# A change to a kernel

A Trainium2 kernel in raw Bass. Each change is traced through the code before it is run; then its result is given, and at the end why.

## The inputs

From the reference program:

~~~python
D_MODEL = 1024
BATCH = 1
SEQ = 256
DEPTH = 2
CHUNK = 64
Q_BLOCK = 128
HEAD_DIM = 64
N_GROUP_HEADS = 4
N_GROUPS = 4
D_MIX = N_GROUPS * N_GROUP_HEADS * HEAD_DIM
EPS = 1e-6
A_HEADS = N_GROUP_HEADS
A_Q_LORA = 192
A_KV_LORA = 128
A_NOPE = 64
A_ROPE = 32
A_V = HEAD_DIM
ROPE_BASE = 10000.0
B_HEADS = N_GROUP_HEADS
B_HALF = HEAD_DIM // 2
B_V = HEAD_DIM
C_HEADS = N_GROUP_HEADS
C_PREV_CHUNKS = 8
C_REL_CLIP = 128
D_HEADS = N_GROUP_HEADS
D_KV_HEADS = 2
D_WINDOW = 128
D_PREV_CHUNKS = D_WINDOW // CHUNK - 1
T5_BUCKETS = 32
T5_MAX_DIST = 128
T5_HEADS = B_HEADS + D_HEADS
PEER_HEADS = 8
PEER_N_KEYS = 128
PEER_EXPERTS = PEER_N_KEYS * PEER_N_KEYS
PEER_D_KEY = 256
PEER_TOPK = 16
PEER_BLOCK = 128
A_COLS = A_Q_LORA + A_KV_LORA + A_ROPE
B_COLS = 3 * B_HEADS * HEAD_DIM
C_COLS = 3 * C_HEADS * HEAD_DIM
D_COLS = D_HEADS * HEAD_DIM + 2 * D_KV_HEADS * HEAD_DIM
P_IN = A_COLS + B_COLS + C_COLS + D_COLS
kernel_name = "hybrid_parallel_heads_peer_encoder"
def setup_inputs(seed: int = 0) -> dict:
    key = jax.random.key(seed)
    ks = jax.random.split(key, 24)
    def nrm(k, shape, scale):
        return jax.random.normal(k, shape, F32) * scale
    def gain(k, shape):
        return 1.0 + 0.02 * jax.random.normal(k, shape, F32)
    return {
        "x": nrm(ks[0], (BATCH, SEQ, D_MODEL), 1.0),
        "norm_mix": gain(ks[1], (DEPTH, D_MODEL)),
        "w_in": nrm(ks[2], (DEPTH, D_MODEL, P_IN), D_MODEL ** -0.5),
        "mla_q_norm": gain(ks[3], (DEPTH, A_Q_LORA)),
        "mla_kv_norm": gain(ks[4], (DEPTH, A_KV_LORA)),
        "w_uq": nrm(ks[5], (DEPTH, A_Q_LORA, A_HEADS * (A_NOPE + A_ROPE)), A_Q_LORA ** -0.5),
        "w_ukv": nrm(ks[6], (DEPTH, A_KV_LORA, A_HEADS * (A_NOPE + A_V)), A_KV_LORA ** -0.5),
        "qkn_a": gain(ks[7], (DEPTH, 2, A_NOPE + A_ROPE)),
        "qkn_b": gain(ks[8], (DEPTH, 2, B_HALF)),
        "diff_lambda": nrm(ks[9], (DEPTH, 4, B_HALF), 0.1),
        "qkn_c": gain(ks[10], (DEPTH, 2, HEAD_DIM)),
        "relpos_c": nrm(ks[11], (DEPTH, C_HEADS, 2 * C_REL_CLIP + 1), 0.1),
        "qkn_d": gain(ks[12], (DEPTH, 2, HEAD_DIM)),
        "sinks_d": nrm(ks[13], (DEPTH, D_HEADS), 0.5),
        "t5_bias": nrm(ks[14], (T5_BUCKETS, T5_HEADS), 0.1),
        "norm_out": gain(ks[15], (DEPTH, D_MIX)),
        "w_out": nrm(ks[16], (DEPTH, D_MIX, D_MODEL), D_MIX ** -0.5),
        "norm_ffn": gain(ks[17], (DEPTH, D_MODEL)),
        "peer_wq": nrm(ks[18], (DEPTH, D_MODEL, PEER_HEADS * PEER_D_KEY), D_MODEL ** -0.5),
        "peer_keys": nrm(ks[19], (DEPTH, PEER_HEADS, 2, PEER_N_KEYS, PEER_D_KEY // 2), (PEER_D_KEY // 2) ** -0.5),
        "peer_u": nrm(ks[20], (DEPTH, PEER_EXPERTS, D_MODEL), D_MODEL ** -0.5),
        "peer_v": nrm(ks[21], (DEPTH, PEER_EXPERTS, D_MODEL), PEER_HEADS ** -0.5),
    }
def setup_inputs(seed=0):
    import zlib
    import numpy as np
    out = dict(_drawn_inputs(seed))
    spreads = {}
    factors = {'mla_q_norm': 3.414, 'qkn_b': 2.897, 'qkn_d': 3.008, 'sinks_d': 64.0}
    for name, (base, spread) in spreads.items():
        noise = np.random.default_rng([zlib.crc32(name.encode()), seed]).standard_normal(out[name].shape)
        drawn = base * np.exp(spread * noise) if base else spread * noise
        out[name] = __import__('jax').numpy.asarray(drawn.astype(out[name].dtype))
    for name, factor in factors.items():
        out[name] = (out[name] * factor).astype(out[name].dtype)
    return out
~~~

## The kernel

This version passes the check below. Parts that the changes do not touch are left out, as marked.

~~~python
from contextlib import ExitStack
import math
import numpy as np
import concourse.bass as bass
from concourse import mybir
F32 = mybir.dt.float32
F32R = mybir.dt.float32r
U32 = mybir.dt.uint32
ALU = mybir.AluOpType
ACT = mybir.ActivationFunctionType
X = mybir.AxisListType.X
P = 128
D = 1024
SEQ = 256
NT = SEQ // P
KD = D // P
DEPTH = 2
EPS = 1e-6
NEG = -1e30
HEADS = 16
HD = 64
Q_LORA, KV_LORA, NOPE, ROPE = 192, 128, 64, 32
AQK = NOPE + ROPE
A0, B0, C0, D0, P_IN = 0, 352, 1120, 1888, 2400
KR0 = Q_LORA + KV_LORA
# ... lines 26 to 32 stand in the diff
QUAD = 4
# ... lines 34 to 38 left out
FIRST = [sum(TOPK // (c + 1) for c in range(a)) for a in range(TOPK)]
# ... lines 40 to 42 left out
KORDER = (0, 2, 1, 3, 4, 6, 5, 7)
GT = 4
HK = KD // 2 * P
NSMALL = 24 + 9 + 2 * AQK + P + 4 + 2
# ... lines 47 to 55 left out
def constants():
    c = {}
    c["ident"] = np.eye(P, dtype=np.float32)
    c["iota"] = np.tile(np.arange(P, dtype=np.float32), (P, 1))
    half = ROPE // 2
    inv = np.float32(10000.0) ** (-np.arange(half, dtype=np.float32) / np.float32(half))
# ... lines 62 to 69 stand in the diff
        m[64 * (h // 2):64 * (h // 2) + 64, 12 + h] = 1
# ... lines 71 to 74 left out
    c["rank"] = np.tile(np.concatenate([FIRST[1:], np.diff(FIRST)]).astype(np.float32), (P, 1))
    return {k: np.ascontiguousarray(v, dtype=np.float32) for k, v in c.items()}
def lay_out(inputs):
    a = {name: np.asarray(inputs[name]) for name in _INS}
    out = {"x": a["x"].reshape(NT, P, D)}
    col = lambda name, l: a[name][l].reshape(-1, P).T
# ... lines 81 to 106 left out
    for c, (c0, n, _) in enumerate(CHUNKS):
# ... lines 108 to 117 left out
def over(ap, axis, n):
    a = ap.unsqueeze(axis)
    shape = list(a.shape)
    shape[axis] = n
    return a.broadcast_to(shape)
def build(nc, t, out):
    ctx = ExitStack()
    with ctx:
        ctx.enter_context(nc.allow_non_contiguous_dma(reason="gains laid one to a partition"))
        def sb(name, shape, dt=F32):
            return ctx.enter_context(nc.sbuf_tensor(name, shape, dt))
# ... lines 129 to 133 left out
        wh, wl = sb("wh", [P, 2, KD * P], F32R), sb("wl", [P, 2, KD * P], F32R)
        gh, gl = sb("gh", [P, 2, SEQ], F32R), sb("gl", [P, 2, SEQ], F32R)
# ... lines 136 to 142 stand in the diff
        small = sb("small", [P, NSMALL])
        gain = small[:, 0:24].rearrange("p (u k) -> p u k", u=3)
        gcol = small[:, 24:33]
        rows_sb = small[:, 33:33 + 2 * AQK + P]
        sink, lam_init = small[:, NSMALL - 6:NSMALL - 2], small[:, NSMALL - 2:]
        rsx = sb("rsx", [P, NT, 1])
        gqm = sb("gqm", [P, 16])
# ... lines 150 to 152 left out
        lamt = sb("lamt", [P, 8])
        sx = sb("sx", [P, 2, NT])
        ss, ms, rs = sb("ss", [P, NT, NSTAT]), sb("ms", [P, NT, NSTAT]), sb("rs", [P, NT, NSTAT])
# ... lines 156 to 160 left out
        hsq = lists[:, :, :].rearrange("p (b a) n -> p b (a n)", b=2)
# ... lines 162 to 164 left out
        ps = ctx.enter_context(nc.psum_tensor("ps", [P, 8, 512], F32))
# ... lines 166 to 172 left out
        qt = part(6144, 20 * SEQ).rearrange("p (u t) -> p u t", u=20)
        kt = part(11264, 9 * SEQ).rearrange("p (u t) -> p u t", u=9)
        qka = part(4096, NT * 8 * AQK).rearrange("p (t h d) -> p t h d", t=NT, h=8)
        va = part(5632, NT * 256).rearrange("p (t n) -> p t n", t=NT)
# ... lines 177 to 181 left out
        qsq = part(2048, NT * 8 * AQK).rearrange("p (t h d) -> p t h d", t=NT, h=8)
# ... lines 183 to 196 left out
        wuq = nat[0:AQK, 2, 0:2 * 384].rearrange("p (c n) -> p c n", c=2)
        wukv = nat[:, 3, 0:512]
        cqt = nat[:, 0, 0:3 * SEQ].rearrange("p (u t) -> p u t", u=3)
# ... lines 200 to 205 left out
        same_b = ab[:, 1024:2048].rearrange("p (n m) -> p n m", m=TOPK)
# ... lines 207 to 212 stand in the diff
        s_const, s_ident, s_x = sem("const_in"), sem("ident_in"), [sem(f"x_in{tt}") for tt in range(NT)]
        pre_small, pre_key = ([sem(f"{n}_in{l}") for l in range(DEPTH)] for n in ("small", "key"))
        pre_win = [[sem(f"win{c}_in{l}") for c in range(NWC)] for l in range(DEPTH)]
# ... lines 216 to 223 left out
        ld_bias, ld_up, ld_wout, rms_ready = (S(n) for n in ("ld_bias", "ld_up", "ld_wout", "rms_ready"))
# ... lines 225 to 231 stand in the diff
         wq_high, wq_rest, high_ready, high_used, rest_ready, prod_done, act_stored,
# ... lines 233 to 239 stand in the diff
            "wq_high wq_rest high_ready high_used rest_ready prod_done act_stored "
# ... lines 241 to 263 left out
        NG = len(groups)
# ... lines 265 to 267 left out
            def step(self, ins):
                ins.then_inc(self.s, 1)
                self.n = self.n + 1
                self.eng.wait_ge(self.s, self.n)
# ... lines 272 to 287 left out
        NPI = NWC * KD
        wh4, wl4 = (w[:, :, :].rearrange("p a (b n) -> p (a b) n", b=2) for w in (wh, wl))
# ... lines 290 to 295 stand in the diff
            with nc.Block() as block:
                @block.sync
                def _(sp):
# ... lines 299 to 304 left out
                    if l == 0:
                        sp.dma_start(x[:, 0, :], t["x"][0]).then_inc(s_x[0], 16)
                        sp.dma_start(ident[:, :], t["ident"]).then_inc(s_ident, 16)
# ... lines 308 to 314 stand in the diff
                    sp.dma_start(wuq.rearrange("p c n -> p (c n)"), t["w_uq"][l]).then_inc(ld_up, 16)
                    sp.dma_start(wukv, t["w_ukv"][l]).then_inc(ld_up, 16)
# ... lines 317 to 322 left out
                    sp.wait_ge(w_used, NPI)
                    sp.dma_start(wout.rearrange("p k n -> p (k n)"), t["w_out"][l]).then_inc(ld_wout, 16)
                    sp.wait_ge(heads_ready, NT)
                    for c in range(4):
                        if c == 3:
                            sp.wait_ge(w_used, len(pieces))
# ... lines 329 to 376 left out
                def _(pool):
# ... lines 378 to 395 left out
                    def rest_u(q, s):
                        pool.wait_ge(prod_done, q * QUAD + (s + 1))
                        for half in range(2):
                            c = slice(half * HK, half * HK + HK)
                            pool.wait_ge(high_ready, q * (2 * QUAD) + (2 * s + half + 1))
                            nc.gpsimd.tensor_tensor(wl[:, s % 2, c], nat[:, s, c], wh[:, s % 2, c].bitcast(F32), ALU.subtract).then_inc(rest_pool, 1)
# ... lines 402 to 405 left out
                def _(pe):
                    def tr(dst, src):
                        return nc.tensor.transpose(dst, src, ident[:, :])
                    def mm(dst, a, b, first, last):
                        return nc.tensor.matmul(dst, a, b, start=first, stop=last)
                    if l == 0:
                        pe.wait_ge(s_ident, 16)
                    def transposed(src, wait, done):
# ... lines 414 to 419 left out
                    def x_in(tt):
# ... lines 421 to 442 stand in the diff
                            for u, (c, n) in enumerate(((0, AQK), (AQK, AQK), (Q_LORA, KV_LORA))):
                                ins = tr(ps[0:n, u // 2, (u % 2) * SEQ + tt * P:(u % 2) * SEQ + tt * P + P], h[:, tt, c:c + n])
                        ins.then_inc(cqt_done, 1)
                    def up_project():
                        pe.wait_ge(cqt_ready, 1)
                        pe.wait_ge(ld_up, 32)
                        for tt in range(NT):
                            tk = slice(tt * P, (tt + 1) * P)
                            mm(ps[:, 2 + tt, 0:384], cqt[0:AQK, 0, tk], wuq[:, 0, :], True, False)
                            mm(ps[:, 2 + tt, 0:384], cqt[0:AQK, 1, tk], wuq[:, 1, :], False, True)
                            mm(ps[:, tt, :], cqt[:, 2, tk], wukv, True, True).then_inc(up_done, 1)
                    def hcols(c):
                        return lambda tt: h[:, tt, c:c + P]
                    def dq(g):
                        return lambda tt: dqn[:, tt, g, :, :].rearrange("p v d -> p (v d)")
                    def aqk(n):
                        return lambda tt: qka[:, tt, n, :]
                    units = [(2, [hcols(B0), hcols(B0 + 128)]), (2, [hcols(B0 + 256), hcols(B0 + 384)]),
# ... lines 461 to 480 stand in the diff
                    turn_compressed()
# ... lines 482 to 503 stand in the diff
                            ins = mm(ps[:, g % 3, i * n:(i + 1) * n], qt[0:K, qu, tt * P:(tt + 1) * P], kt[0:K, ku, 0:n], True, True)
                        ins.then_inc(sc_done, 1)
# ... lines 506 to 511 stand in the diff
                            ins = tr(ps[:, 3 + g % 3, i * P:(i + 1) * P], probs[:, g % 3, i * P:(i + 1) * P])
                        ins.then_inc(pt_done, 1)
                    def mix(g):
# ... lines 515 to 518 left out
                        for i in range(len(ms_)):
                            v = vcols(kind, ms_[i][3])
                            for kb in range(tt + 1):
# ... lines 522 to 531 stand in the diff
                    transposed(lambda tt, c: oall[:, tt, :, :].rearrange("p h d -> p (h d)")[:, c:c + P],
                               lambda tt: pe.wait_ge(heads_ready, tt + 1), ht_done)
                    pe.wait_ge(o_ready, NG)
                    for half in range(2):
                        for n, k in enumerate(KORDER):
                            if half == 0:
                                pe.wait_ge(fl_ready, KD + n + 1)
                            piece(NPI + half * KD + n, [4 + tt * 2 + half for tt in range(NT)], k)
                    transposed(lambda tt, c: xn2[:, tt, c:c + P], lambda tt: pe.wait_ge(xn_ready, tt + 1), xt_done)
                    def key_scores(s):
# ... lines 542 to 544 left out
                        for tt in range(NT):
                            tk = slice(tt * P, (tt + 1) * P)
# ... lines 547 to 550 left out
                    for s in range(NSEG):
# ... lines 552 to 555 left out
                        for n, k in enumerate(KORDER):
                            if s == 0:
                                pe.wait_ge(fh_ready, 2 * KD + n + 1)
# ... lines 559 to 616 left out
                    def quad_v(q, first=False, last=False):
                        for s in range(QUAD):
                            b = s % 2
                            for half in range(2):
# ... lines 621 to 625 left out
                                for tt in range(NT):
                                    tk = slice(tt * P, (tt + 1) * P)
# ... lines 628 to 638 left out
                def _(act):
                    A = nc.scalar.activation
                    def squares_of_x(fresh):
                        for half in range(2):
                            for tt in range(NT):
                                if not fresh:
                                    act.wait_ge(x_ready, half * NT + tt + 1)
                                elif l == 0:
                                    act.wait_ge(s_x[tt], 16)
                                square_x(tt, half).then_inc(xsq_done, 1)
# ... lines 649 to 672 stand in the diff
                        for n in range(KD):
                            k, src = of_input(n)
                            act.wait_ge(done, before + k // 2 + 1)
                            if n >= 2:
                                act.wait_ge(fl_ready, KD * u + n - 1)
                            A(fh[:, k, :], src, ACT.Copy, scale=gain[:, u, k:k + 1]).then_inc(fh_ready, 1)
                    def high_pieces(a, b):
                        for n in range(a, b):
                            if n % KD == 0 and n < NPI:
                                act.wait_ge(pre_win[l][n // KD], 16)
                            if n == NPI:
                                act.wait_ge(ld_wout, 16)
                            if n >= 4:
# ... lines 686 to 721 stand in the diff
                        act.wait_ge(negmax_ready, g + 1)
# ... lines 723 to 732 left out
                    def turned(g):
                        act.wait_ge(pt_done, g + 1)
# ... lines 735 to 748 stand in the diff
                            high_pieces(NPI, NPI + 4)
# ... lines 750 to 754 left out
                    def high_q(s):
                        if s % 4 == 0:
                            act.wait_ge(ld_wq[s // 4], 16)
                        if s == 0:
                            act.wait_ge(w_used, len(pieces))
                        if s >= 2:
                            act.wait_ge(qp_done, s - 1)
                        A(wh[:, s % 2, :].rearrange("p (k c) -> p k c", k=KD), wq_seg(s), ACT.Copy).then_inc(wq_high, 1)
# ... lines 763 to 766 left out
                    def raw_scores(s):
                        act.wait_ge(ks_done, s + 1)
                        A(sraw[:, :, s, :], ps[:, 6 + s % 2, 0:SEQ].rearrange("p (t k) -> p t k", t=NT), ACT.Copy).then_inc(sraw_ready, 1)
                    for s in range(NSEG):
# ... lines 771 to 774 left out
                        A(qsst[:, s % 2, :], ps[:, 4 + s % 2, 0:SEQ], ACT.Square).then_inc(qst_ready, 1)
# ... lines 776 to 871 left out
                def _(dve):
# ... lines 873 to 876 left out
                    def mean(o, a, b, scale, dst=None):
                        for i in range(4):
                            mean_part(i, o, a, b, scale, dst)
                    def mean_part(i, o, a, b, scale, to=None):
# ... lines 881 to 889 left out
                        else:
                            ch.step(v.tensor_scalar(m, ss[c], scale, EPS, ALU.mult, ALU.add))
# ... lines 892 to 897 stand in the diff
                        for n in range(KD):
                            k, src = of_input(n)
# ... lines 900 to 915 stand in the diff
                    l2 = lam4[:, :, :].rearrange("p (a b) d -> p a b d", b=2)
                    ch.step(v.tensor_tensor(l2[:, :, 0, :], l2[:, :, 0, :], l2[:, :, 1, :], ALU.mult))
# ... lines 918 to 972 stand in the diff
                    ch.step(ins)
                    x1, x2 = qka[:, :, :, NOPE:NOPE + 16], qka[:, :, :, NOPE + 16:]
                    r = [qsq[:, :, :, 16 * i:16 * i + 16] for i in range(4)]
                    cos, sin = (over(rope[:, i, :, :], 2, 8) for i in range(2))
                    for dst, a, b in ((r[0], x1, cos), (r[1], x2, sin), (r[2], x1, sin), (r[3], x2, cos)):
                        ins = v.tensor_tensor(dst, a, b, ALU.mult)
# ... lines 979 to 988 stand in the diff
# ... lines 989 to 992 left out
                        src = ps[:, b, 0:m * n]
                        dst = scores[:, b, 0:m * n]
# ... lines 995 to 1006 left out
                        red = v.tensor_reduce(negmax[:, b4, 0:m], dst.rearrange("p (h k) -> p h k", k=n), X, ALU.max, negate=kind != "D")
# ... lines 1008 to 1014 left out
                    def mixed(g):
# ... lines 1016 to 1021 left out
                        src = ps[:, 6 + g % 2, 0:m * HD]
                        if kind == "B":
# ... lines 1024 to 1030 left out
                            v.tensor_tensor(oall[:, tt, h0:h0 + w, :], oall[:, tt, h0:h0 + w, :], t0, ALU.add).then_inc(o_ready, 1)
                        else:
                            h0 = HROW[kind] + ms_[0][3]
# ... lines 1034 to 1043 stand in the diff
                            return ch.step(v.tensor_reduce(ss[:, tt, 0:HEADS], osq[:, tt, :, :], X, ALU.add))
                        if part_ < 5:
                            return mean_part(part_ - 1, tt, 1, slice(0, HEADS), 1.0 / HD)
                        ch.step(v.tensor_scalar(rs[:, tt, 4:8], rs[:, tt, 4:8], lam_init[:, 1:2], None, ALU.mult))
                        v.tensor_tensor(oall[:, tt, :, :], oall[:, tt, :, :], over(rs[:, tt, 0:HEADS], 2, HD), ALU.mult).then_inc(heads_ready, 1)
# ... lines 1049 to 1058 left out
                    def add_to_x(tt, half, bank):
                        xv = x[:, tt, half * 512:half * 512 + 512]
                        return v.tensor_tensor(xv, xv, ps[:, bank + tt * 2 + half, :], ALU.add)
                    for half in range(2):
# ... lines 1063 to 1069 stand in the diff
                    def rest_u(s, count):
                        dve.wait_ge(prod_done, count + 1)
                        for half in range(2):
                            c = slice(half * HK, half * HK + HK)
                            dve.wait_ge(high_ready, count * 2 + (half + 1))
                            v.tensor_tensor(wl[:, s % 2, c], nat[:, s, c], wh[:, s % 2, c].bitcast(F32), ALU.subtract).then_inc(rest_ready, 1)
# ... lines 1076 to 1285 left out
~~~

## The check

Each version is built for the chip and then run in the instruction-level simulator with its race detector on. The run must end, and the outputs must be finite and agree with the reference within bounds. A version can fail by a data race, a semaphore race, a deadlock, NaN or inf, wrong values, a read of memory that it has not written, or a refusal by the build. The simulator fills memory that was never written with NaN and refuses most reads of bytes that still belong to an earlier tile. The race detector takes semaphore waits and drains, with what follows from them, as order. Queue order serves between TensorE's matmuls and transposes, except in the row-tile case below; on another engine it does not order a compute instruction's write after an earlier compute instruction's read, whatever the distance. It also counts as data races, when nothing orders them, two engines on one PSUM bank and 32-partition quadrant, reads included; two matmuls from different row tiles of one tiling mode into one bank and quadrant; and two Pool instructions in which different Q7 cores both read or both write the same 16 partitions, the cores being counted from each operand's start partition. A wait on an engine's compute instruction covers its earlier compute instructions. Most reads of SBUF or PSUM bytes last written under another tensor's name are refused, padding included.

## Change 1, to the kernel above

~~~diff
--- before.py
+++ after.py
@@ -26,7 +26,7 @@
 CHUNKS = [(A0, 352, Q_LORA + KV_LORA), (B0, 512, 512), (C0, 512, 512), (D0, 512, 384), (B0 + 512, 256, 0), (C0 + 512, 256, 0)]
 NWC = len(CHUNKS)
 WIN_FREE = [-(-(4096 + 8 * sum(n for _, n, _ in CHUNKS[:c + 1])) // 1024) + 1 for c in range(NWC)]
-STATS = [(0, [(0, 1, Q_LORA), (Q_LORA, 1, KV_LORA)]), (2, [(0, 16, 32)]), (18, [(0, 8, 64)]), (26, [(0, 6, 64)])]
+STATS = [[(0, 1, Q_LORA), (Q_LORA, 1, KV_LORA)], [(0, 16, 32)], [(0, 8, 64)], [(0, 6, 64)]]
 NSTAT = 32
 PH, NK, TOPK, DK = 8, 128, 16, 128
 NSEG = PH * 2
@@ -62,8 +62,6 @@
     ang = np.arange(SEQ, dtype=np.float32)[:, None] * inv[None, :]
     cs = np.stack([np.cos(ang), np.sin(ang)], 1).astype(np.float32)
     c["rope"] = np.ascontiguousarray(cs.reshape(NT, P, 2, half).transpose(1, 2, 0, 3)).reshape(P, -1)
-    sizes = [Q_LORA, KV_LORA] + [32] * 16 + [64] * 8 + [64] * 6
-    c["invn"] = np.tile((1.0 / np.array(sizes)).astype(np.float32), (P, 1))
     m = np.zeros((P, 16), np.float32)
     for h in range(4):
         m[64 * (h % 2):64 * (h % 2) + 64, h] = 1
@@ -136,7 +134,7 @@
         ab = sb("ab", [P, 2048])
         grid = sb("grid", [P, NK * SEQ])
         ident, iota = sb("ident", [P, P]), sb("iota", [P, P])
-        rope, invn = sb("rope", [P, 2, NT, 16]), sb("invn", [P, NSTAT])
+        rope = sb("rope", [P, 2, NT, 16])
         rowmask, ones = sb("rowmask", [P, 16]), sb("ones", [P, 1])
         rank = sb("rank", [P, 2 * (TOPK - 1)])
         root, root2, magic = sb("root", [P, NT, NSTAT]), sb("root2", [P, NT, NSTAT]), sb("magic", [P, NT, NSTAT], U32)
@@ -207,6 +205,7 @@
         delta = rows_sb[:, 0:NCOMB * (TOPK - 1)].rearrange("p (c m) -> p c m", m=TOPK - 1)
         pos, posf = ikt[:, :].bitcast(U32).rearrange("p (c k) -> p c k", k=TOPK), jkt[:, :].rearrange("p (c k) -> p c k", k=TOPK)
         iota_ps = ps[:, 2, 0:P]
+        stat = [ps[:, 3, 384 + 32 * i:416 + 32 * i].rearrange("p (t n) -> p t n", t=NT) for i in range(3)]
         hota = ab[:, 0:1024].rearrange("p (b t i) -> p b t i", b=2, t=GT)
         hotb = ab[:, 1024:2048].rearrange("p (b t i) -> p b t i", b=2, t=GT)
         outv = out.rearrange("a (t p) d -> p (a t) d", p=P)
@@ -225,7 +224,7 @@
         ld_wq = [S(f"ld_wq{c}") for c in range(4)]
         nat_in = [S(f"nat_in{s}") for s in range(4)]
         dve_chain = S("dve_chain")
-        (xsq_done, xn_ready, xt_done, w_high, w_rest, w_used, h_ready, hsq_ready, sq_used, gqm_ready, hn_ready,
+        (xsq_done, xn_ready, xt_done, w_high, w_rest, w_used, h_ready, hsq_ready, sq_used, gqm_ready, hn_ready, rs_used, kr_ready,
          cqt_done, cqt_ready, up_done, up_copied, qka_ready, tr_done, q_evicted, k_evicted,
          sc_done, sc_read, negmax_ready, probs_ready, pt_done, pt_ready, pv_done, o_ready, osq_ready, heads_ready,
          ht_done, x_ready, fh_ready, fl_ready, qp_done, qst_ready, ks_done, sraw_ready,
@@ -233,7 +232,7 @@
          rest_pool, prepped, ones_ready, gelu_used, gh_ready, gl_first,
          lists_ready, best_shift, wexp_ready, lists_t, listt_ready, hots_ready, dist_ready, hota_act, gate_done, gated,
          gv_high, gv_rest, y_done, y_half, lam_ready) = (S(n) for n in (
-            "xsq_done xn_ready xt_done w_high w_rest w_used h_ready hsq_ready sq_used gqm_ready hn_ready "
+            "xsq_done xn_ready xt_done w_high w_rest w_used h_ready hsq_ready sq_used gqm_ready hn_ready rs_used kr_ready "
             "cqt_done cqt_ready up_done up_copied qka_ready tr_done q_evicted k_evicted "
             "sc_done sc_read negmax_ready probs_ready pt_done pt_ready pv_done o_ready osq_ready heads_ready "
             "ht_done x_ready fh_ready fl_ready qp_done qst_ready ks_done sraw_ready "
@@ -290,6 +289,10 @@
         def of_input(n):
             k = KORDER[n]
             return k, ps[:, k // 2, k % 2 * SEQ:k % 2 * SEQ + SEQ]
+        def in_bank(c, tt):
+            return 6 + tt if c in (1, 3) else 4 + tt
+        def in_col(c):
+            return SEQ if c == NWC - 1 else 0
         def wq_seg(s):
             return wq[s // 4][:, :, (s % 4) * DK:(s % 4 + 1) * DK]
         for l in range(DEPTH):
@@ -308,7 +311,7 @@
                         sp.dma_start(x[:, 1, :], t["x"][1]).then_inc(s_x[1], 16)
                         load_small(0)
                         load_in(0, 0)
-                        for dst, name in ((invn, "invn"), (rowmask, "rowmask"), (iota, "iota"), (rank, "rank")):
+                        for dst, name in ((rowmask, "rowmask"), (iota, "iota"), (rank, "rank")):
                             sp.dma_start(dst[:, :], t[name]).then_inc(s_const, 16)
                         sp.dma_start(rope[:, :, :, :].rearrange("p c t n -> p (c t n)"), t["rope"]).then_inc(s_const, 16)
                         load_in(0, 1)
@@ -421,22 +424,22 @@
                         if l == 0:
                             pe.wait_ge(s_x[tt], 16)
                     transposed(lambda tt, c: x[:, tt, c:c + P], x_in, xt_done)
-                    def piece(n, banks, k):
+                    def piece(n, banks, k, c0=0):
                         w = pieces[n][1]
                         pe.wait_ge(w_high, n + 1)
                         pe.wait_ge(w_rest, n + 1)
                         for tt in range(NT):
                             tk = slice(tt * P, (tt + 1) * P)
                             for i, (a_, w_) in enumerate(((fh, wh4), (fh, wl4), (fl, wh4))):
-                                ins = mm(ps[:, banks[tt], 0:w], a_[:, k, tk], w_[:, n % 4, 0:w], k == 0 and i == 0, k == KORDER[-1] and i == 2)
+                                ins = mm(ps[:, banks[tt], c0:c0 + w], a_[:, k, tk], w_[:, n % 4, 0:w], k == 0 and i == 0, k == KORDER[-1] and i == 2)
                         ins.then_inc(w_used, 1)
-                    def project(c):
-                        if c >= 2:
-                            pe.wait_ge(h_ready, 2 * c - 2)
-                        for n, k in enumerate(KORDER):
+                    def project(c, lo=0, hi=KD):
+                        if c >= 2 and lo == 0:
+                            pe.wait_ge(h_ready, min(2 * c - 2, 6))
+                        for n in range(lo, hi):
                             if c == 0:
                                 pe.wait_ge(fl_ready, n + 1)
-                            piece(c * KD + n, [4 + (c * NT + tt) % 4 for tt in range(NT)], k)
+                            piece(c * KD + n, [in_bank(c, tt) for tt in range(NT)], KORDER[n], in_col(c))
                     def turn_compressed():
                         pe.wait_ge(hn_ready, 1)
                         for tt in range(NT):
@@ -461,20 +464,21 @@
                              (3, [hcols(C0), hcols(C0 + 128)]), (3, [hcols(C0 + 256), hcols(C0 + 384)]),
                              (4, [dq(0), dq(1)]), (4, [hcols(D0 + 256)])]
                     units += [(None, [aqk(n), aqk(n + 1)]) for n in range(0, 8, 2)]
-                    free = {4: (q_evicted, 1), 5: (k_evicted, 1), 6: (q_evicted, 2), 7: (k_evicted, 2), 8: (q_evicted, 3), 9: (k_evicted, 3)}
+                    home = {0: (0, up_copied, 2), 1: (1, up_copied, 2), 2: (2, up_copied, 2), 3: (6, h_ready, 7), 6: (7, h_ready, 8),
+                            7: (1, k_evicted, 1), 8: (0, q_evicted, 1), 9: (6, k_evicted, 2), 4: (2, q_evicted, 2), 5: (7, q_evicted, 3)}
                     def turn_units(g):
                         need, srcs = units[g]
+                        bank, empty, count = home[g]
                         if need:
                             pe.wait_ge(hn_ready, need)
                         else:
                             pe.wait_ge(qka_ready, 1)
-                        if g in free:
-                            pe.wait_ge(*free[g])
+                        pe.wait_ge(empty, count)
                         rows = P if need else AQK
                         for u, src in enumerate(srcs):
                             for tt in range(NT):
                                 c = u * SEQ + tt * P
-                                ins = tr(ps[0:rows, g % 4, c:c + P], src(tt))
+                                ins = tr(ps[0:rows, bank, c:c + P], src(tt))
                         ins.then_inc(tr_done, 1)
                     project(0)
                     project(1)
@@ -482,22 +486,20 @@
                     project(2)
                     up_project()
                     project(3)
-                    pe.wait_ge(up_copied, 2)
-                    turn_units(0)
-                    turn_units(1)
+                    for g in range(4):
+                        turn_units(g)
                     project(4)
-                    turn_units(2)
-                    turn_units(3)
-                    project(5)
+                    for g in range(6, 10):
+                        turn_units(g)
                     turn_units(4)
                     turn_units(5)
-                    for g in range(6, 10):
-                        turn_units(g)
-                    pe.wait_ge(q_evicted, 7)
-                    pe.wait_ge(k_evicted, 3)
+                    project(5, 0, KD // 2)
                     def score(g):
                         kind, tt, ms_ = groups[g]
                         n = P * (tt + 1)
+                        if g == 0:
+                            pe.wait_ge(q_evicted, 7)
+                            pe.wait_ge(k_evicted, 3)
                         if g >= 3:
                             pe.wait_ge(sc_read, g - 2)
                         for i, (qu, ku, K, _) in enumerate(ms_):
@@ -506,6 +508,8 @@
                     def turn(g):
                         kind, tt, ms_ = groups[g]
                         pe.wait_ge(probs_ready, g + 1)
+                        if g == 1:
+                            pe.wait_ge(h_ready, NWC * NT)
                         if g >= 3:
                             pe.wait_ge(pt_ready, g - 2)
                         for i in range(4):
@@ -522,10 +526,13 @@
                                 c = (i * (tt + 1) + kb) * P
                                 ins = mm(ps[:, 6 + g % 2, i * HD:(i + 1) * HD], pt[g % 2][:, c:c + P], v(kb), kb == 0, kb == tt)
                         ins.then_inc(pv_done, 1)
-                    for i in range(NG + 3):
-                        if i < NG:
+                    for g in range(3):
+                        score(g)
+                    project(5, KD // 2)
+                    for i in range(2, NG + 3):
+                        if 3 <= i < NG:
                             score(i)
-                        if 2 <= i < NG + 2:
+                        if i < NG + 2:
                             turn(i - 2)
                         if i >= 3:
                             mix(i - 3)
@@ -649,24 +656,29 @@
                     def evict(n):
                         c, tt = n // NT, n % NT
                         a, w, nw = CHUNKS[c]
+                        src = ps[:, in_bank(c, tt), in_col(c):in_col(c) + w]
                         act.wait_ge(w_used, (c + 1) * KD)
                         act.wait_ge(rms_ready, 1)
                         if nw:
                             if n >= 2:
                                 act.wait_ge(sq_used, n - 1)
-                            A(hsq[:, n % 2, 0:nw], ps[:, 4 + n % 4, 0:nw], ACT.Square, scale=rsx[:, tt, :]).then_inc(hsq_ready, 1)
-                        A(h[:, tt, a:a + w], ps[:, 4 + n % 4, 0:w], ACT.Copy, scale=rsx[:, tt, :]).then_inc(h_ready, 1)
+                            A(hsq[:, n % 2, 0:nw], src[:, 0:nw], ACT.Square, scale=rsx[:, tt, :]).then_inc(hsq_ready, 1)
+                        A(h[:, tt, a:a + w], src, ACT.Copy, scale=rsx[:, tt, :]).then_inc(h_ready, 1)
                     outs = {0: [(4 + n, n // 4) for n in range(8)], 2: [(n, n // 2) for n in range(4)],
                             4: [(12 + n, n % 2) for n in range(4)]}
-                    def evict_units(g):
-                        act.wait_ge(tr_done, g + 1)
+                    UORDER = (0, 1, 2, 3, 6, 7, 8, 9, 4, 5)
+                    UBANK = (0, 1, 2, 6, 2, 7, 7, 1, 0, 6)
+                    def evict_units(g, part_=None):
+                        bank = UBANK[g]
+                        act.wait_ge(tr_done, UORDER.index(g) + 1)
                         if g in outs:
-                            for qu, u in outs[g]:
-                                ins = A(qt[:, qu, :], ps[:, g % 4, u * SEQ:(u + 1) * SEQ], ACT.Copy, scale=gqm[:, qu:qu + 1])
+                            for qu, u in outs[g] if part_ is None else outs[g][4 * part_:4 * part_ + 4]:
+                                ins = A(qt[:, qu, :], ps[:, bank, u * SEQ:(u + 1) * SEQ], ACT.Copy, scale=gqm[:, qu:qu + 1])
                         else:
                             dst = qt[0:AQK, 16 + 2 * (g - 6):18 + 2 * (g - 6), :] if g < 8 else kt[0:AQK, 5 + 2 * (g - 8):7 + 2 * (g - 8), :]
-                            ins = A(dst.rearrange("p u t -> p (u t)"), ps[0:AQK, g % 4, :], ACT.Copy)
-                        ins.then_inc(q_evicted, 1)
+                            ins = A(dst.rearrange("p u t -> p (u t)"), ps[0:AQK, bank, :], ACT.Copy)
+                        if part_ != 0:
+                            ins.then_inc(q_evicted, 1)
                     def high_input(u):
                         act.wait_ge(pre_small[l], 16)
                         done, before = ((xt_done, 0), (ht_done, 0), (xt_done, 4))[u]
@@ -686,36 +698,48 @@
                                 act.wait_ge(w_used, n - 3)
                             src, w = pieces[n]
                             A(wh4[:, n % 4, 0:w], src, ACT.Copy).then_inc(w_high, 1)
-                    high_pieces(0, 4)
-                    high_input(0)
-                    squares_of_x(True)
-                    high_pieces(4, KD)
-                    if l == 0:
-                        act.wait_ge(s_const, 5 * 16)
-                    for c in range(4):
-                        high_pieces((c + 1) * KD, (c + 1) * KD + 4)
-                        evict(NT * c)
-                        evict(NT * c + 1)
-                        if c < 3:
-                            high_pieces((c + 1) * KD + 4, (c + 2) * KD)
-                    for tt in range(NT):
+                    def up_copy(tt):
                         act.wait_ge(up_done, tt + 1)
                         kv = ps[:, tt, :].rearrange("p (h d) -> p h d", h=4)
                         A(qka[:, tt, 0:4, :], ps[:, 2 + tt, 0:384].rearrange("p (h d) -> p h d", h=4), ACT.Copy)
                         A(qka[:, tt, 4:8, 0:NOPE], kv[:, :, 0:NOPE], ACT.Copy)
                         A(va[:, tt, :].rearrange("p (h d) -> p h d", h=4), kv[:, :, NOPE:], ACT.Copy).then_inc(up_copied, 1)
+                    high_pieces(0, 4)
+                    high_input(0)
+                    high_pieces(4, KD)
+                    squares_of_x(True)
+                    if l == 0:
+                        act.wait_ge(s_const, 4 * 16)
+                    high_pieces(KD, KD + 4)
+                    evict(0)
+                    evict(1)
+                    act.wait_ge(lam_ready, 1)
+                    A(lamt[:, 2:4], lamt[:, 0:2], ACT.Exp).then_inc(lam_ready, 1)
+                    high_pieces(KD + 4, 2 * KD + 4)
+                    evict(2)
+                    evict(3)
+                    high_pieces(2 * KD + 4, 3 * KD + 4)
+                    evict(4)
+                    evict(5)
+                    high_pieces(3 * KD + 4, 3 * KD + 6)
+                    up_copy(0)
+                    high_pieces(3 * KD + 6, 3 * KD + 7)
+                    up_copy(1)
+                    high_pieces(3 * KD + 7, 4 * KD + 4)
+                    evict(6)
+                    evict(7)
                     act.wait_ge(gqm_ready, 1)
-                    high_pieces(4 * KD + 4, 5 * KD + 4)
-                    for n in range(8, 10):
-                        evict(n)
+                    evict_units(0, 0)
+                    high_pieces(4 * KD + 4, 4 * KD + 6)
+                    evict_units(0, 1)
+                    high_pieces(4 * KD + 6, 5 * KD)
+                    evict_units(2)
+                    high_pieces(5 * KD, 5 * KD + 4)
+                    evict(8)
+                    evict(9)
+                    for g in (6, 7, 8, 9, 4):
+                        evict_units(g)
                     high_pieces(5 * KD + 4, NPI)
-                    evict_units(0)
-                    for n in range(10, 12):
-                        evict(n)
-                    evict_units(2)
-                    evict_units(4)
-                    for g in range(6, 10):
-                        evict_units(g)
                     def numerators(g):
                         kind, tt, ms_ = groups[g]
                         n, b, b4 = P * (tt + 1), g % 3, g % 4
@@ -735,14 +759,15 @@
                         if g >= 2:
                             act.wait_ge(pv_done, g - 1)
                         A(pt[g % 2], ps[:, 3 + g % 3, :], ACT.Copy).then_inc(pt_ready, 1)
-                    act.wait_ge(lam_ready, 1)
-                    A(lamt[:, 2:4], lamt[:, 0:2], ACT.Exp).then_inc(lam_ready, 1)
                     def square_heads(tt, need):
                         act.wait_ge(o_ready, need)
                         A(osq[:, tt, :, :].rearrange("p h d -> p (h d)"), oall[:, tt, :, :].rearrange("p h d -> p (h d)"), ACT.Square).then_inc(osq_ready, 1)
                     for i in range(NG + 1):
                         if i < NG:
                             numerators(i)
+                        if i == 0:
+                            evict(10)
+                            evict(11)
                         if i:
                             turned(i - 1)
                         if i == NG0:
@@ -892,6 +917,20 @@
                         ch.step(v.tensor_scalar(u, m.bitcast(U32), 1, None, ALU.logical_shift_right))
                         v.tensor_scalar(m, m, -0.5, None, ALU.mult)
                         ch.step(v.tensor_scalar(y.bitcast(U32), u, -1.0, float(0x5f3759df), ALU.mult, ALU.add))
+                    def mean_ps(w, scales):
+                        m, y, u = (a[:, :, 0:w] for a in stat)
+                        mh, t_ = ms[:, :, 0:w], root2[:, :, 0:w]
+                        for c, (a, b, scale) in enumerate(scales):
+                            ins = v.tensor_scalar(m[:, :, a:b], m[:, :, a:b], scale, EPS, ALU.mult, ALU.add)
+                        ch.step(ins)
+                        ch.step(v.tensor_scalar(u.bitcast(U32), m.bitcast(U32), 1, None, ALU.logical_shift_right))
+                        v.tensor_scalar(mh, m, -0.5, None, ALU.mult)
+                        ch.step(v.tensor_scalar(y.bitcast(U32), u.bitcast(U32), -1.0, float(0x5f3759df), ALU.mult, ALU.add))
+                        for i in range(3):
+                            ch.step(v.tensor_tensor(t_, mh, y, ALU.mult))
+                            ch.step(v.tensor_tensor(t_, t_, y, ALU.mult))
+                            ch.step(v.scalar_tensor_tensor(out=y, in0=t_, scalar=1.5, in1=y, op0=ALU.add, op1=ALU.mult))
+                        return y
                     def normed(dst, tt):
                         v.tensor_scalar(dst[:, tt, :], x[:, tt, :], rs[:, tt, 0:1], None, ALU.mult).then_inc(xn_ready, 1)
                     def rest_input(u):
@@ -900,16 +939,18 @@
                             dve.wait_ge(fh_ready, KD * u + n + 1)
                             v.scalar_tensor_tensor(out=fl[:, k, :], in0=src, scalar=gain[:, u, k:k + 1], in1=fh[:, k, :].bitcast(F32),
                                                    op0=ALU.mult, op1=ALU.subtract).then_inc(fl_ready, 1)
-                    def mean_x(times, dst=None):
-                        dve.wait_ge(xsq_done, times * 2 * NT)
+                    def mean_x():
+                        dve.wait_ge(xsq_done, 2 * 2 * NT)
                         ch.step(v.tensor_tensor(ss[:, :, 0], sx[:, 0, :], sx[:, 1, :], ALU.add))
-                        mean(0, NT, slice(0, 1), 1.0 / D, dst)
+                        mean(0, NT, slice(0, 1), 1.0 / D)
                     dve.wait_ge(pre_small[l], 16)
                     rest_input(0)
-                    mean_x(1, rsx[:, :, :])
-                    dve.sem_inc(rms_ready, 1)
+                    dve.wait_ge(fl_ready, KD)
+                    dve.wait_ge(xsq_done, 2 * NT)
+                    ch.step(v.tensor_tensor(stat[0][:, :, 0], sx[:, 0, :], sx[:, 1, :], ALU.add))
+                    v.tensor_copy(rsx[:, :, :], mean_ps(1, [(0, 1, 1.0 / D)])).then_inc(rms_ready, 1)
                     if l == 0:
-                        dve.wait_ge(s_const, 5 * 16)
+                        dve.wait_ge(s_const, 4 * 16)
                     for a, b, c in ((0, 4, 5), (4, 12, 3), (12, 16, 7)):
                         ins = v.tensor_scalar(gqm[:, a:b], rowmask[:, a:b], gcol[:, c:c + 1], None, ALU.mult)
                     ins.then_inc(gqm_ready, 1)
@@ -918,55 +959,66 @@
                     v.tensor_reduce(lamt[:, 0:2], l2[:, :, 0, :], X, ALU.add).then_inc(lam_ready, 1)
                     def norm_chunk(c):
                         a = CHUNKS[c][0]
-                        o0, groups_ = STATS[c]
+                        groups_ = STATS[c]
+                        if c:
+                            dve.wait_ge(rs_used, c)
+                        else:
+                            dve.wait_ge(rms_ready, 1)
                         for tt in range(NT):
                             n = c * NT + tt
                             dve.wait_ge(hsq_ready, n + 1)
-                            o = o0
+                            o = 0
                             for col, k, w in groups_:
-                                ins = v.tensor_reduce(ss[:, tt, o:o + k], hsq[:, n % 2, col:col + k * w].rearrange("p (n w) -> p n w", n=k), X, ALU.add)
+                                ins = v.tensor_reduce(stat[0][:, tt, o:o + k], hsq[:, n % 2, col:col + k * w].rearrange("p (n w) -> p n w", n=k), X, ALU.add)
                                 o += k
                             ins.then_inc(sq_used, 1)
                         dve.wait_ge(sq_used, c * NT + NT)
-                        mean(0, NT, slice(o0, o), None)
+                        if c == 0:
+                            rs_ = mean_ps(o, [(0, 1, 1.0 / Q_LORA), (1, 2, 1.0 / KV_LORA)])
+                        else:
+                            rs_ = mean_ps(o, [(0, o, 1.0 / groups_[0][2])])
                         dve.wait_ge(h_ready, c * NT + NT)
                         for tt in range(NT):
                             if c == 3:
                                 hv = h[:, tt, D0:D0 + 256].rearrange("p (v g d) -> p v g d", v=2, g=2)
                                 v.tensor_tensor(dqn[:, tt, :, :, :].rearrange("p g v d -> p v g d"), hv,
-                                                over(rs[:, tt, 26:30].rearrange("p (v g) -> p v g", v=2), 3, HD), ALU.mult)
-                            o = o0
+                                                over(rs_[:, tt, 0:4].rearrange("p (v g) -> p v g", v=2), 3, HD), ALU.mult)
+                            o = 0
                             for col, k, w in groups_:
                                 if c == 3:
-                                    col, k, o = 256, 2, 30
+                                    col, k, o = 256, 2, 4
                                 hv = h[:, tt, a + col:a + col + k * w].rearrange("p (n w) -> p n w", n=k)
-                                ins = v.tensor_tensor(hv, hv, over(rs[:, tt, o:o + k], 2, w), ALU.mult)
+                                ins = v.tensor_tensor(hv, hv, over(rs_[:, tt, o:o + k], 2, w), ALU.mult)
                                 o += k
                         ins.then_inc(hn_ready, 1)
+                        dve.wait_ge(hn_ready, c + 1)
+                        dve.sem_inc(rs_used, 1)
                     norm_chunk(0)
                     norm_chunk(1)
                     dve.wait_ge(cqt_done, 1)
                     v.tensor_scalar(cqt[0:AQK, 0, :], ps[0:AQK, 0, 0:SEQ], gcol[0:AQK, 0:1], None, ALU.mult)
                     v.tensor_scalar(cqt[0:AQK, 1, :], ps[0:AQK, 0, SEQ:], gcol[0:AQK, 1:2], None, ALU.mult)
                     v.tensor_scalar(cqt[:, 2, :], ps[:, 1, 0:SEQ], gcol[:, 2:3], None, ALU.mult).then_inc(cqt_ready, 1)
+                    dve.wait_ge(lam_ready, 2)
+                    ch.step(v.tensor_tensor(lamt[:, 4:5], lamt[:, 2:3], lamt[:, 3:4], ALU.subtract))
+                    ch.step(v.tensor_tensor(lamt[:, 4:5], lamt[:, 4:5], lam_init[:, 0:1], ALU.add))
+                    ch.step(v.tensor_scalar(lamt[:, 5:6], lamt[:, 4:5], -1.0, None, ALU.mult))
                     norm_chunk(2)
-                    norm_chunk(3)
+                    def keys_out(n, g, bank, u0, w, c):
+                        dve.wait_ge(tr_done, n)
+                        v.tensor_scalar(kt[:, u0:u0 + w, :].rearrange("p u t -> p (u t)"), ps[:, bank, 0:w * SEQ],
+                                        gcol[:, c:c + 1], None, ALU.mult).then_inc(k_evicted, 1)
                     for tt in range(NT):
-                        ins = v.tensor_copy(qka[:, tt, 4:8, NOPE:], over(h[:, tt, KR0:KR0 + ROPE], 1, 4))
-                    ins.then_inc(hn_ready, 1)
-                    def keys_out(n, g, u0, w, c):
-                        dve.wait_ge(tr_done, g + 1)
-                        v.tensor_scalar(kt[:, u0:u0 + w, :].rearrange("p u t -> p (u t)"), ps[:, g % 4, 0:w * SEQ],
-                                        gcol[:, c:c + 1], None, ALU.mult).then_inc(k_evicted, 1)
-                    keys_out(0, 1, 2, 2, 4)
+                        v.tensor_copy(qka[:, tt, 4:8, NOPE:], over(h[:, tt, KR0:KR0 + ROPE], 1, 4)).then_inc(kr_ready, 1)
+                    dve.wait_ge(kr_ready, NT)
                     dve.wait_ge(up_copied, 2)
-                    dve.wait_ge(hn_ready, 5)
                     ch.step(v.tensor_tensor(qsq, qka, qka, ALU.mult))
-                    ch.step(v.tensor_reduce(ss[:, :, 0:8], qsq, X, ALU.add))
-                    mean(0, NT, slice(0, 8), 1.0 / AQK)
+                    ch.step(v.tensor_reduce(stat[0][:, :, 0:8], qsq, X, ALU.add))
+                    rs_ = mean_ps(8, [(0, 8, 1.0 / AQK)])
                     for tt in range(NT):
-                        ins = v.tensor_tensor(qka[:, tt, :, :], qka[:, tt, :, :], over(rs[:, tt, 0:8], 2, AQK), ALU.mult)
+                        ins = v.tensor_tensor(qka[:, tt, :, :], qka[:, tt, :, :], over(rs_[:, tt, :], 2, AQK), ALU.mult)
                     ch.step(ins)
+                    keys_out(2, 1, 1, 2, 2, 4)
                     for tt in range(NT):
                         qv = qka[:, tt, :, :].rearrange("p (a h) d -> p a h d", a=2)
                         ins = v.tensor_tensor(qv, qv, over(ga[:, :, :], 2, 4), ALU.mult)
@@ -979,10 +1031,11 @@
                     ch.step(ins)
                     v.tensor_tensor(x1, r[0], r[1], ALU.subtract)
                     v.tensor_tensor(x2, r[2], r[3], ALU.add).then_inc(qka_ready, 1)
-                    keys_out(1, 3, 0, 2, 6)
-                    keys_out(2, 5, 4, 1, 8)
+                    keys_out(4, 3, 6, 0, 2, 6)
+                    dve.wait_ge(qka_ready, 1)
+                    norm_chunk(3)
+                    keys_out(10, 5, 7, 4, 1, 8)
                     dve.wait_ge(ld_bias, 16)
-                    dve.wait_ge(qka_ready, 1)
                     def biased(g):
                         kind, tt, ms_ = groups[g]
                         n, b, b4, m = P * (tt + 1), g % 3, g % 4, len(ms_)
@@ -1034,10 +1087,6 @@
                             v.tensor_tensor(oall[:, tt, h0:h0 + m, :], src.rearrange("p (h d) -> p h d", d=HD),
                                             over(rinv[:, b, 0:m], 2, HD), ALU.mult).then_inc(o_ready, 1)
                     eq_o = best[:, 0:8, :].rearrange("p a b -> p (a b)").rearrange("p (h d) -> p h d", d=HD)
-                    dve.wait_ge(lam_ready, 2)
-                    ch.step(v.tensor_tensor(lamt[:, 4:5], lamt[:, 2:3], lamt[:, 3:4], ALU.subtract))
-                    ch.step(v.tensor_tensor(lamt[:, 4:5], lamt[:, 4:5], lam_init[:, 0:1], ALU.add))
-                    ch.step(v.tensor_scalar(lamt[:, 5:6], lamt[:, 4:5], -1.0, None, ALU.mult))
                     def norm_heads(tt, part_):
                         if part_ == 0:
                             dve.wait_ge(osq_ready, tt + 1)
@@ -1063,7 +1112,7 @@
                         dve.wait_ge(w_used, NPI + KD * (half + 1))
                         for tt in range(NT):
                             add_to_x(tt, half, 4).then_inc(x_ready, 1)
-                    mean_x(2)
+                    mean_x()
                     normed(xn2, 0)
                     normed(xn2, 1)
                     rest_input(2)
~~~

### Trace

1. The diff, hunk by hunk.
 - STATS loses its offsets; `invn` and its load go, so `s_const` has four loads.
 - `stat` is three [P, NT, 16] views at columns 384..479 of PSUM bank 3.
 - New semaphores `rs_used`, `kr_ready`.
 - `in_bank`/`in_col`: chunks 1 and 3 use banks 6, 7; chunks 0, 2, 4 use 4, 5; chunk 5 uses 4, 5 at columns 256..511.
 - PE: `piece` takes c0, `project` takes lo/hi, units get `home` banks, chunk 5 is split around the first three scores, waits move.
 - ACT: evictions reordered, `up_copy` named, chunk 5 evicted inside the group loop, the lambda Exp moved early.
 - DVE: `mean_ps` on PSUM, `norm_chunk` uses `stat`, chunk 3's norm moves after the qka work, lambda arithmetic moves early.

2. Bank 3 while `stat` is live: who else touches it? `high_input`/`rest_input(0)` read the transposed x in banks 0..3, bank 3 holding k=6,7. DVE writes `stat[0]` after `fl_ready` KD (its own reads done) and `xsq_done` 2*NT. `squares_of_x(True)` follows `high_input(0)` and `high_pieces(4, KD)` on ACT; a wait on an engine's compute instruction covers its earlier compute instructions, so ACT's bank 3 reads are over. PE's x transposes came before. This closes for the first use.

3. `up_project` writes `ps[:, 2 + tt, 0:384]`, so tt=1 writes bank 3, columns 0..383. Is DVE in bank 3 then? PE waits `cqt_ready` 1, which DVE raises after norm_chunk(0) and norm_chunk(1). The next DVE use is norm_chunk(2), first a wait on `rs_used` 2 and `hsq_ready` 5, then a reduce into `stat[0]`, bank 3. `hsq_ready` 5 comes from evict(4), which waits `w_used` 3*KD = 24. On PE the order is `project(2)`, `up_project`, `project(3)`. `w_used` 24 arrives at the end of project(2), before up_project. So PE's bank 3 matmul (quadrants 0..3) and DVE's reduce in bank 3 need an order between them.

4. What might order them: PE's up_project waits `cqt_ready` and `ld_up` 32. DVE after `cqt_ready` does the lambda steps with `lam_ready` 2, then norm_chunk(2). `lam_ready` 2 comes from ACT after evict(1). `hsq_ready` 5 comes from evict(4), and ACT's preceding `high_pieces(2 * KD + 4, 3 * KD + 4)` runs n up to 27, each with n >= 4 waiting `w_used` n-3, that is 24 for n=27. So ACT reaches evict(4) at `w_used` 24, the last piece of project(2). No wait in this path needs `up_done` or a piece of project(3). DVE's `tensor_reduce` for n=4 waits only `hsq_ready` 5, and `up_copied` is waited on only after norm_chunk(2).

5. Does the reverse path order it, with the matmul after the DVE accesses? up_project's waits are only `cqt_ready` 1 and `ld_up` 32, both satisfiable before norm_chunk(2). `turn_compressed` writes banks 0 and 1 and precedes project(2). No other wait is printed inside `up_project`. So PE's `mm(ps[:, 3, 0:384], ...)` and DVE's reduces into bank 3 have no order from either side.

6. ACT also reads bank 3: `up_copy(1)` reads `ps[:, 3, 0:384]` after `up_done` 2. DVE in norm_chunk(2) runs `mean_ps` on bank 3 meanwhile. up_copy(1) comes after `high_pieces(3 * KD + 6, 3 * KD + 7)`, n=30, `w_used` 27. Does DVE wait for `up_copied` before that? `dve.wait_ge(up_copied, 2)` stands after norm_chunk(2) and the kr copies. Does ACT wait on DVE's completion? The pieces wait on `w_used`, whose matmuls wait on `w_rest`. The low halves' producer is in left-out lines; `nc.gpsimd` can write SBUF low parts, and DVE shows no such rest work in the printed head. evict(4) and evict(5) wait `sq_used` 3 and 4: n=5 waits `sq_used` 4, already reached by chunk 1. So evict(5) does not wait for chunk 2's reduces, and nothing orders ACT's copy after DVE's chain either.

7. Are columns disjoint, and does that help? Matmul columns 0..383, `stat` columns 384..479: the bytes differ. The Trainium skill's page on PSUM says the hazard is by bank and 32-partition quadrant, not address, and that ScalarE reads against VectorE collide too. All operands cover 128 partitions. The check counts two engines on one bank and quadrant as a race, so disjoint columns give no shelter.

8. Does the race detector count it by order or by simulated time? The check names two engines on one PSUM bank and quadrant as data races. If by missing order, steps 4 to 6 suffice. If by overlap in time: PE runs up_project right after project(2), six short matmuls, while ACT must first evict 512 columns with Square before DVE's reduce, so those may miss each other; but up_copy(1) follows two evictions and several pieces, while norm_chunk(2) holds reduces, about a dozen chained steps and scaling reads, so overlap there is plausible.

9. Accumulation: does up_project's `start=True` in bank 3 disturb `stat`? It clears bits, not data; engine writes ignore them. Values survive.

10. Later bank 3 uses. `home` avoids bank 3 for units. norm_chunk(3) follows `qka_ready` on DVE, with `stat` at bank 3. `turn(0)` writes `ps[:, 3, ...]` after `probs_ready` 1, downstream of `negmax_ready` 1, after DVE's norm_chunk(3) reads; the `hn_ready` 4 wait covers them. That closes.

11. Chunk 5 in banks 4, 5, columns 256..511: evict(8), (9) read columns 0..255 of 4, 5; project(5) waits `h_ready` min(8,6) = 6, and chunk 4's evictions give `h_ready` 9, 10. Before project(5) PE passes unit 9, whose home wait is `k_evicted` 2, and unit 4's `q_evicted` 2. `q_evicted` increments: unit 0 part 1, unit 2, then 6, 7, 8, 9, 4. Unit 5 waits `q_evicted` 3, which follows evict(8) and evict(9) on ACT. Bank 4 and 5 reads are done before project(5), so that is ordered. turn(1) waits `h_ready` 12 before writing bank 4; turn(2) bank 5 likewise. Closed.

12. Deadlock check: unit 8 needs `q_evicted` 1, unit 7 `k_evicted` 1 (DVE keys_out of unit 1, `tr_done` 2), unit 9 `k_evicted` 2 with `keys_out(4, 3, ...)` at `tr_done` 4, unit 4 `hn_ready` 4. norm_chunk(3) needs `qka_ready` only from itself. Units 2 and 3 need `hn_ready` 3, satisfied after norm_chunk(2). Unit 3 also needs `h_ready` 7, after evict(6). No cycle is seen.

13. `mean_ps` operands: `scalar_tensor_tensor(out=y, in0=t_, in1=y)` has one PSUM tensor input, `tensor_tensor(t_, mh, y)` one; the u writes are 4-byte. Legal.

14. Weighing: the strongest finding is bank 3 shared by up_project or `up_copy(1)` and norm_chunk(2), with no printed wait either way. An unseen line in the Pool's low-half work is unlikely to order DVE. The forecast is a bank conflict reported as a data race; a pass would need the detector to ignore unordered neighbours that miss in time.

Verdict before the run: it fails with a data race (chance of passing: 14 in 100).

### Result

The version failed with a data race.

~~~text
PsumBankConflict: PSUM bank conflict (core 0): DVE WRITE(ps) and the earlier PE WRITE(ps) both use PSUM bank 3, partitions 0-31, and nothing orders them: the earlier instruction is PE instruction #171 and engine DVE is only synchronized with PE instructions through #166.
Prior Instruction I-988 :  PE Matmult out=[dt.float32@ps_set+1536:[[4096, 128], [1, 384]]] in=[dt.float32@nat_set+2432:[[4096, 96], [1, 384]], dt.float32@nat_set+384:[[4096, 96], [1, 128]]] start_tensor_calc=False stop_tensor_calc=True tile_size=(128, 128) tile_position=(0, 0) 
Current Instruction I-4331 : DVE TensorReduce wait:S[hsq_ready]>=5 out=[dt.float32@ps_set+1920:[[4096, 128], [1, 8]]] in=[dt.float32@lists_set:[[1024, 128], [64, 8], [1, 64]]] op=AluOpType.add axis=AxisListType.X  update:S[sq_used]++1
~~~

## Trying a fix

Steps 4 to 6 found it: I-988 is `up_project`'s second-block matmul in bank 3, I-4331 the first reduce of `norm_chunk(2)` at column 384. DVE must wait behind both that matmul and `up_copy(1)`, so `up_copied` 2 has to precede `norm_chunk(2)`.

~~~diff
--- before.py
+++ after.py
@@ -1004,4 +1004,5 @@
                     ch.step(v.tensor_tensor(lamt[:, 4:5], lamt[:, 4:5], lam_init[:, 0:1], ALU.add))
                     ch.step(v.tensor_scalar(lamt[:, 5:6], lamt[:, 4:5], -1.0, None, ALU.mult))
+                    dve.wait_ge(up_copied, 2)
                     norm_chunk(2)
                     def keys_out(n, g, bank, u0, w, c):
@@ -1012,5 +1013,4 @@
                         v.tensor_copy(qka[:, tt, 4:8, NOPE:], over(h[:, tt, KR0:KR0 + ROPE], 1, 4)).then_inc(kr_ready, 1)
                     dve.wait_ge(kr_ready, NT)
-                    dve.wait_ge(up_copied, 2)
                     ch.step(v.tensor_tensor(qsq, qka, qka, ALU.mult))
                     ch.step(v.tensor_reduce(stat[0][:, :, 0:8], qsq, X, ALU.add))
~~~

`up_copied` 2 follows `up_done` 2 and ACT's last bank 3 read; `cqt_ready` already puts `norm_chunk(1)` before the matmul. No cycle appears: before `up_copy(1)`, ACT needs `sq_used` at most 4 and `w_used` 27, neither from `norm_chunk(2)`; `evict(6)`, which needs `sq_used` 5, comes later. The qka work stays behind the moved wait. The remaining risk is a second fault hidden behind this one, perhaps in left-out lines, so a pass is more likely than not. Chance of passing: 77 in 100.

The patched version passed the check.

The run confirms that the moved wait clears the race and closes no cycle; the patched version was not run on a chip. It cures the fault and keeps `stat` in bank 3, but gives up the overlap of `norm_chunk(2)` with `up_project` and `up_copy`. "has to precede" is too strong: keeping the statistics in SBUF, as before, would also serve. Another PSUM bank would need its own order checked, since `up_project` writes banks 0 to 3 and chunks 2 and 3 use banks 4 to 7 at this point. "ACT's last bank 3 read" is false: `turned` later reads `ps[:, 3 + g % 3, :]`.

## Why change 1 failed

The rule comes from the stated check and the Trainium skill's PSUM page: the hazard goes by bank and 32-partition quadrant, so disjoint columns do not help. The old kernel kept these statistics in SBUF (`ss`, `ms`, `rs`), which protected the same matmul.

On a chip overlapping accesses raise `PSUM_COLLISION` and spoil data; whether they would overlap in time is not run.

The trace in hindsight. The forecast before the first run was right. Steps 3 to 5 decided it, and they hold. The result settles step 8's doubt: the message reports missing order. Step 6's second pair, `up_copy(1)` against DVE in bank 3, is not named by the message; its reasoning holds on the printed lines but leans on left-out code for `w_rest`. The patched version orders that pair too, since `up_copied` 2 comes after the read. Step 11's order for `project(5)` agrees with the printed waits: `q_evicted` 3 follows `evict(9)`.

To carry over. When a change moves scratch values into spare columns of a PSUM bank, list every engine's use of that bank during the values' life. For each pair of accesses by different engines that share a 32-partition quadrant, find the waits that order them, directly or through other engines, whatever the columns.
